# A change to a kernel

A Trainium2 kernel in Tile. Each change is traced through the code before it is run; then its result is given, and at the end why.

## The inputs

From the reference program:

~~~python
D_MODEL = 1024
BATCH = 1
SEQ = 2048
DEPTH = 1
N_META = 16
CHUNK = 64
N_PAD = CHUNK - N_META
DN_HEADS = 4
DN_DK = 128
DN_DV = 128
CONV_K = 4
GLA_HEADS = 4
GLA_DK = 64
GLA_DV = 128
GLA_RANK = 16
GLA_NORMALIZER = 16.0
D_FF = 4 * D_MODEL
EPS = 1e-6
DN_QK = DN_HEADS * DN_DK
DN_V = DN_HEADS * DN_DV
GLA_QK = GLA_HEADS * GLA_DK
GLA_V = GLA_HEADS * GLA_DV
MIX_WIDTH = DN_V + GLA_V
SPLITS = (DN_QK, DN_QK, DN_V, DN_V, DN_HEADS, DN_HEADS, GLA_QK, GLA_QK, GLA_V, GLA_V, GLA_RANK)
IN_WIDTH = DN_QK * 2 + DN_V * 2 + DN_HEADS * 2 + GLA_QK * 2 + GLA_V * 2 + GLA_RANK
kernel_name = "hymba_gdn_gla_hybrid"
_drawn_inputs = setup_inputs
def setup_inputs(seed: int = 0) -> dict:
    key = jax.random.key(seed)
    ks = jax.random.split(key, 20)
    f32 = jnp.float32
    x = jax.random.normal(ks[0], (BATCH, SEQ, D_MODEL), f32)
    meta_tokens = jax.random.normal(ks[1], (N_META, D_MODEL), f32)
    norm1_g = 1.0 + 0.02 * jax.random.normal(ks[2], (DEPTH, D_MODEL), f32)
    w_in = jax.random.normal(ks[3], (DEPTH, D_MODEL, IN_WIDTH), f32) * D_MODEL ** -0.5
    conv_w = jax.random.normal(ks[4], (DEPTH, CONV_K, 2 * DN_QK + DN_V), f32) * CONV_K ** -0.5
    a_log = jnp.log(jax.random.uniform(ks[5], (DEPTH, DN_HEADS), f32, 1.0, 16.0))
    dt = jnp.exp(jax.random.uniform(ks[6], (DEPTH, DN_HEADS), f32, math_log(0.001), math_log(0.1)))
    dt_bias = dt + jnp.log(-jnp.expm1(-dt))
    dn_norm_g = 1.0 + 0.02 * jax.random.normal(ks[7], (DEPTH, DN_DV), f32)
    gla_w2 = jax.random.normal(ks[8], (DEPTH, GLA_RANK, GLA_QK), f32) * GLA_RANK ** -0.5
    gla_b = 0.01 * jax.random.normal(ks[9], (DEPTH, GLA_QK), f32)
    gla_norm_g = 1.0 + 0.02 * jax.random.normal(ks[10], (DEPTH, GLA_DV), f32)
    w_out = jax.random.normal(ks[11], (DEPTH, MIX_WIDTH, D_MODEL), f32) * MIX_WIDTH ** -0.5
    norm2_g = 1.0 + 0.02 * jax.random.normal(ks[12], (DEPTH, D_MODEL), f32)
    w_up = jax.random.normal(ks[13], (DEPTH, D_MODEL, D_FF), f32) * D_MODEL ** -0.5
    w_down = jax.random.normal(ks[14], (DEPTH, D_FF, D_MODEL), f32) * D_FF ** -0.5
    final_norm_g = 1.0 + 0.02 * jax.random.normal(ks[15], (D_MODEL,), f32)
    return {"x": x, "meta_tokens": meta_tokens, "norm1_g": norm1_g, "w_in": w_in, "conv_w": conv_w,
            "a_log": a_log, "dt_bias": dt_bias, "dn_norm_g": dn_norm_g, "gla_w2": gla_w2, "gla_b": gla_b,
            "gla_norm_g": gla_norm_g, "w_out": w_out, "norm2_g": norm2_g, "w_up": w_up, "w_down": w_down,
            "final_norm_g": final_norm_g}
def setup_inputs(seed=0):
    import zlib
    import numpy as np
    out = dict(_drawn_inputs(seed))
    spreads = {}
    factors = {'dn_norm_g': 7.003,
     'gla_b': 8.0,
     'gla_norm_g': 6.291,
     'norm2_g': 3.431,
     'final_norm_g': 2.85}
    for name, (base, spread) in spreads.items():
        noise = np.random.default_rng([zlib.crc32(name.encode()), seed]).standard_normal(out[name].shape)
        drawn = base * np.exp(spread * noise) if base else spread * noise
        out[name] = __import__('jax').numpy.asarray(drawn.astype(out[name].dtype))
    for name, factor in factors.items():
        out[name] = (out[name] * factor).astype(out[name].dtype)
    return out
~~~

## The kernel

This version passes the check below. Parts that the changes do not touch are left out, as marked.

~~~python
from contextlib import ExitStack
import numpy as np
import concourse.bass as bass
import concourse.tile as tile
from concourse import mybir
from concourse._compat import with_exitstack
F32 = mybir.dt.float32
F32R = mybir.dt.float32r
I32 = mybir.dt.int32
AF = mybir.ActivationFunctionType
ALU = mybir.AluOpType
PSUM = bass.MemoryType.PSUM
DRAM = bass.MemoryType.DRAM
D = 1024
SEQ = 2048
NMETA = 16
EPS = 1e-6
TB = 512
NB = SEQ // TB
C = 128
NCH = SEQ // C
NK = D // 128
NTOK = 390
NEG = -1.0e30
HP = 300
SH = 2.0**-24
_x = (np.cos(np.pi * (np.arange(4000) + 0.5) / 4000) + 1) / 2
LOG1P = [
    float(c)
    for c in np.polynomial.Chebyshev.fit(_x, np.log1p(_x) / _x, 9, domain=[0, 1])
    .convert(kind=np.polynomial.Polynomial)
    .coef
]
@with_exitstack
def hybrid_kernel(ctx: ExitStack, tc: tile.TileContext, I: dict, out: bass.AP):
    nc = tc.nc
    V, A, G, T = nc.vector, nc.scalar, nc.gpsimd, nc.tensor
    cp = ctx.enter_context(tc.tile_pool(name="const", bufs=1))
    dp = ctx.enter_context(tc.tile_pool(name="scratch", bufs=1, space=DRAM))
    mmp = ctx.enter_context(tc.tile_pool(name="mmp", bufs=4, space=PSUM))
    wp = ctx.enter_context(tc.tile_pool(name="wts", bufs=2))
    wk = ctx.enter_context(tc.tile_pool(name="work", bufs=2))
    def const(name, shape, src=None, dt=F32):
        t = cp.tile(shape, dt, name=name)
        if src is not None:
            nc.sync.dma_start(out=t, in_=src)
        return t
    ident = const("ident", [128, 128])
    ones = const("ones", [128, 128])
    G.memset(ones, 1.0)
    def mm(name):
        return mmp.tile([128, 512], F32, name=name, tag="mm")
    def h4(t):
        return t.rearrange("p (h c) -> p h c", h=4)
    def t512(name):
        return wk.tile([128, 512], F32, name=name, tag="t512", bufs=4)
    def k4(name, q=wk):
        return q.tile([128, D], F32, name=name, tag="k4", bufs=4)
    def av(name, dt=F32, q=wk):
        return q.tile([128, TB + 4], dt, name=name, tag="av", bufs=8)
    def act(name, q=wk):
        hi = q.tile([128, TB], F32R, name=f"{name}h", tag="ah", bufs=8)
        lo = q.tile([128, TB], F32R, name=f"{name}l", tag="al", bufs=8)
        return hi, lo
    def rsqrt(pool, name, ss, p, n, scale, eps, r=None):
        u = pool.tile([128, n], F32, name=f"{name}_u", tag=f"rsu{n}")
        V.tensor_scalar(out=u[:p], in0=ss, scalar1=scale, scalar2=eps, op0=ALU.mult, op1=ALU.add)
        if r is None:
            r = pool.tile([128, n], F32, name=f"{name}_r", tag=f"rsr{n}")
        G.tensor_tensor(out=r[:p], in0=u[:p], in1=mhalf[:p, 0:n], op=ALU.pow)
        return r
    mhalf = const("mhalf", [128, 16])
    G.memset(mhalf, -0.5)
    def wchunk(src, n, q=wp, eng=V):
        raw = wp.tile([128, 2, 512], F32, name="wraw", tag="wr", bufs=3)
        nc.sync.dma_start(out=raw[:, :, 0:n], in_=src)
        hi = q.tile([128, 2, 512], F32R, name="whi", tag="wh")
        lo = q.tile([128, 2, 512], F32R, name="wlo", tag="wl")
        with tc.high_priority(offset=HP):
            A.copy(out=hi[:, :, 0:n], in_=raw[:, :, 0:n])
            eng.tensor_tensor(
                out=lo[:, :, 0:n], in0=raw[:, :, 0:n], in1=hi[:, :, 0:n].bitcast(F32), op=ALU.subtract
            )
        return raw, hi, lo
    def split(src, hi, lo, scale=None):
        if scale is None:
            A.copy(out=hi, in_=src)
            V.tensor_tensor(out=lo, in0=src, in1=hi.bitcast(F32), op=ALU.subtract)
        else:
            A.activation(out=hi, in_=src, func=AF.Copy, scale=scale)
            V.scalar_tensor_tensor(out=lo, in0=src, scalar=scale, in1=hi.bitcast(F32), op0=ALU.mult, op1=ALU.subtract)
    def mm3(o, a, b, first, last):
        (ah, al), (bh, bl) = a, b
        T.matmul(o, lhsT=ah, rhs=bh, start=first, stop=False)
        T.matmul(o, lhsT=ah, rhs=bl, start=False, stop=False)
        T.matmul(o, lhsT=al, rhs=bh, start=False, stop=last)
    qkv_d = [dp.tile([128, 12, TB], F32, name=f"qkv_d{b}") for b in range(NB)]
    gv_d = [dp.tile([4, 128, 512], F32, name=f"gv_d{b}") for b in range(NB)]
    gate_d = [dp.tile([4, 128, 1024], F32, name=f"gate_d{b}") for b in range(NB)]
    gla_d = [dp.tile([128, 6, TB], F32, name=f"gla_d{b}") for b in range(NB)]
    gcr_d = [dp.tile([16, 128], F32, name=f"gcr_d{b}") for b in range(NB)]
    gcm_d = dp.tile([4, NMETA], F32, name="gcm_d")
    mix_d = [dp.tile([128, 8, TB], F32, name=f"mix_d{b}") for b in range(NB)]
    scan = ctx.enter_context(ExitStack())
    bps = scan.enter_context(tc.tile_pool(name="bps", bufs=4, space=PSUM))
    bp = scan.enter_context(tc.tile_pool(name="scan", bufs=1))
    def ps(name):
        return bps.tile([128, 512], F32, name=name, tag="ps")
    tri = bp.tile([128, 128], F32, name="tri")
    madd = bp.tile([128, 128], F32, name="madd")
    mint = bp.tile([128, 128], I32, name="mint")
    beta = [bp.tile([128, 4, 4], F32, name=f"beta{b}") for b in range(NB)]
    gct = [bp.tile([128, 4, 4], F32, name=f"gct{b}") for b in range(NB)]
    beta_m = bp.tile([NMETA, 1, 4], F32, name="beta_m")
    gct_m = bp.tile([NMETA, 1, 4], F32, name="gct_m")
    S = bp.tile([128, 4, 128], F32, name="S")
    Sg = bp.tile([128, 4, 128], F32, name="Sg")
    G.memset(Sg, 0.0)
    kqv_m = bp.tile([128, 12, NMETA], F32, name="kqv_m")
    gla_m = bp.tile([128, 4, NMETA], F32, name="gla_m")
    gv_m = bp.tile([NMETA, 512], F32, name="gv_m")
    def phase_a(b, kc, late=None):
        convw, tails, g1, ealog, dtb, w2, gb, rmask = kc
        meta = b == 0
        def log1p(e, p, shape, tag):
            q = t512("l1p") if shape == [512] else wk.tile([128] + shape, F32, name="l1p", tag=tag)
            V.tensor_scalar(out=q[:p], in0=e, scalar1=LOG1P[-1], scalar2=None, op0=ALU.mult)
            for ck in LOG1P[-2::-1]:
                yield False
                V.scalar_tensor_tensor(out=q[:p], in0=q[:p], scalar=ck, in1=e, op0=ALU.add, op1=ALU.mult)
            return q
        hT = {}
        def normless(k):
            if k not in hT:
                xk = t512("xk")
                nc.sync.dma_start(out=xk, in_=I["xT"][b, k])
                hT[k] = act("h")
                split(xk, *hT[k], g1[:, k : k + 1])
            return hT[k]
        rt = wk.tile([128, 4], F32, name="rt", tag="rt")
        rb = wk.tile([128, 512], F32, name="rb", tag="rb", bufs=1)
        if meta:
            hm = wk.tile([128, NK, 32], F32, name="hm", tag="hm", bufs=1)
            G.memset(hm, 0.0)
            nc.sync.dma_start(out=hm[:, :, 0:NMETA], in_=I["metaT"])
            V.tensor_tensor(
                out=hm[:, :, 0:NMETA], in0=hm[:, :, 0:NMETA], in1=g1.unsqueeze(2).broadcast_to([128, NK, NMETA]), op=ALU.mult
            )
            eq = wk.tile([128, 2, NMETA], F32, name="eq", tag="eq", bufs=1)
        def stats():
            if late is not None:
                late(0)
            ss = wk.tile([128, 4], F32, name="ss", tag="ss")
            for t in range(4):
                xt = k4("xt")
                r0 = b * TB + t * 128
                nc.sync.dma_start(out=xt, in_=I["x"][r0 : r0 + 128, :])
                A.activation(out=xt, in_=xt, func=AF.Square, accum_out=ss[:, t : t + 1])
            rsqrt(wk, "n1", ss, 128, 4, 1.0 / D, EPS, rt)
            pb = mm("rstd_bc")
            for t in range(4):
                dg = wk.tile([128, 128], F32, name="dg", tag="dg")
                G.tensor_scalar(out=dg, in0=ident, scalar1=rt[:, t : t + 1], scalar2=None, op0=ALU.mult)
                T.matmul(pb[:, t * 128 : (t + 1) * 128], lhsT=ones, rhs=dg, start=True, stop=True)
            A.copy(out=rb, in_=pb)
            if meta:
                xm = k4("xm")
                G.memset(xm, 0.0)
                for q in range(4):
                    nc.sync.dma_start(out=xm[32 * q : 32 * q + NMETA, :], in_=I["meta"])
                ssm = wk.tile([128, 1], F32, name="ssm", tag="ssm", bufs=1)
                A.activation(out=xm, in_=xm, func=AF.Square, accum_out=ssm)
                rm = rsqrt(wk, "n1m", ssm, 128, 1, 1.0 / D, EPS)
                for half in range(2):
                    c0 = 64 * half
                    V.tensor_tensor(
                        out=eq[:, half, :], in0=ident[:, c0 : c0 + NMETA], in1=ident[:, c0 + 32 : c0 + 32 + NMETA], op=ALU.add
                    )
                V.tensor_scalar(out=eq, in0=eq, scalar1=rm, scalar2=None, op0=ALU.mult)
        stages = []
        def step(between):
            for job in list(stages):
                if between or not job[1]:
                    job[1] = next(job[0], None)
                    if job[1] is None:
                        stages.remove(job)
        def group(src, n, chan, evac, on_done, meta_n=0, on_meta=None, mid=None):
            banks = [mm("pa") for _ in range(4)]
            pm = ps("pmeta") if meta_n else None
            mh = meta_n // 2
            for kk in range(4):
                raw, wh, wl = wchunk(src[kk], n, eng=G if kk in (1, 2) else V)
                for j in range(4):
                    for k2 in range(2):
                        k = 2 * kk + k2
                        js = slice(j * 128, (j + 1) * 128)
                        h = normless(k)
                        w = (wh[:, k2, 0:n], wl[:, k2, 0:n])
                        if chan:
                            mm3(banks[j], [x[:, js] for x in w], h, k == 0, k == NK - 1)
                        else:
                            mm3(banks[j][:, 0:n], [x[:, js] for x in h], w, k == 0, k == NK - 1)
                step(False)
                for q in range(4 if meta_n else 0):
                    half, k2 = divmod(q, 2)
                    T.matmul(
                        pm[32 * q : 32 * q + 32, 0:mh],
                        lhsT=hm[:, 2 * kk + k2, :],
                        rhs=raw[:, k2, half * mh : (half + 1) * mh],
                        start=kk == 0,
                        stop=kk == 3,
                    )
            if mid is not None:
                mid()
            if meta_n:
                sb = k4("msb")
                V.tensor_copy(out=sb[:, 0:mh], in_=pm[:, 0:mh])
                po = ps("pmeta2")
                if chan:
                    for j in range(4):
                        c0 = j % 2 * 128
                        T.matmul(
                            po[:, j * NMETA : (j + 1) * NMETA], lhsT=sb[:, c0 : c0 + 128], rhs=eq[:, j // 2, :], start=True, stop=True
                        )
                else:
                    for half in range(2):
                        T.matmul(po[0:NMETA, half * mh : (half + 1) * mh], lhsT=eq[:, half, :], rhs=sb[:, 0:mh], start=True, stop=True)
                on_meta(po)
            st = [evac(j, banks[j]) for j in range(4)]
            step(True)
            for j in range(4):
                on_done(j, st[j])
        def scalars(sm, p, nt, bt, gc, gcr):
            w = [128, nt, 4]
            def tl(name):
                return wk.tile(w, F32, name=name, tag="sm4", bufs=8)
# ... lines 237 to 246 left out
            V.tensor_scalar(out=g[:p], in0=g[:p], scalar1=-1.0, scalar2=None, op0=ALU.mult)
            yield True
            pg = mm("pgc")
            n = nt * 4
            T.matmul(pg[:p, 0:n], lhsT=tri[:p, :p], rhs=g[:p].rearrange("p a b -> p (a b)"), start=True, stop=True)
            V.tensor_copy(out=gc[:p].rearrange("p a b -> p (a b)"), in_=pg[:p, 0:n])
            yield True
            pr = mm("pgr")
            T.transpose(pr[0:n, 0:p], gc[:p].rearrange("p a b -> p (a b)"), ident[:p, :p])
            row = wk.tile([16, 128], F32, name="gcrow", tag="gcrow", bufs=1)
            V.tensor_copy(out=row[0:n, 0:p], in_=pr[0:n, 0:p])
            nc.sync.dma_start(out=gcr, in_=row[0:n, 0:p])
        def gla_decay(sm, p, nt, dst, done=None):
            n = nt * p
            yield True
            pt = mm("pglr")
            for t in range(nt):
                T.transpose(pt[0:16, t * 128 : t * 128 + p], sm[:p, t, 8:24], ident[:p, :p])
            glrT = k4("glrT")[0:16]
            A.copy(out=glrT[:, 0:n], in_=pt[0:16, 0:n])
            for j in range(2):
                yield True
                px = mm("pgla")
                T.matmul(px[:, 0:n], lhsT=w2[:, j * 128 : (j + 1) * 128], rhs=glrT[:, 0:n], start=True, stop=True)
                x = t512("glx")
                V.tensor_scalar(out=x[:, 0:n], in0=px[:, 0:n], scalar1=gb[:, j : j + 1], scalar2=None, op0=ALU.add)
                e = t512("gle")
                A.activation(out=e[:, 0:n], in_=x[:, 0:n], func=AF.Abs)
                A.activation(out=e[:, 0:n], in_=e[:, 0:n], func=AF.Exp, scale=-1.0)
                l = yield from log1p(e[:, 0:n], 128, [512] if n == 512 else [n], f"l1p_{n}")
                V.scalar_tensor_tensor(out=x[:, 0:n], in0=x[:, 0:n], scalar=0.0, in1=l[:, 0:n], op0=ALU.min, op1=ALU.subtract)
                V.tensor_tensor_scan(out=dst[j], data0=rmask[:, 0:n], data1=x[:, 0:n], initial=0.0, op0=ALU.mult, op1=ALU.add)
            if done is not None:
                done()
        sm = wk.tile([128, 4, 24], F32, name="sm", tag="sm")
        def evac_tok(t, pt):
            st = av("tok")
            A.activation(out=st[:, 0:NTOK], in_=pt[:, 0:NTOK], func=AF.Copy, scale=rt[:, t : t + 1])
            return st
        def gate_piece(y, t, c0, n):
            th = t512("gth")
            A.activation(out=th[:, 0:n], in_=y, func=AF.Tanh, scale=0.5)
            V.scalar_tensor_tensor(out=th[:, 0:n], in0=th[:, 0:n], scalar=1.0, in1=y, op0=ALU.add, op1=ALU.mult)
            nc.sync.dma_start(out=gate_d[b][t][:, c0 : c0 + n], in_=th[:, 0:n])
        def done_t0(t, st):
            V.tensor_copy(out=sm[:, t, :], in_=st[:, 0:24])
            nc.sync.dma_start(out=gv_d[b][t][:, 0:366], in_=st[:, 24:NTOK])
        def decays():
            bb = k4("bb").rearrange("p (j c) -> p j c", j=2)
            jobs = [
                scalars(sm, 128, 4, beta[b], gct[b], gcr_d[b]),
                gla_decay(sm, 128, 4, [bb[:, 0, :], bb[:, 1, :]], lambda: nc.sync.dma_start(out=gla_d[b][:, 4:6, :], in_=bb)),
            ]
            if meta:
                jobs.append(scalars(smm, NMETA, 1, beta_m, gct_m, gcm_d))
                jobs.append(gla_decay(smm, NMETA, 1, [gla_m[:, 2, :], gla_m[:, 3, :]]))
            stages.extend([g, next(g)] for g in jobs)
        def done_t1(t, st):
            nc.sync.dma_start(out=gv_d[b][t][:, 366:512], in_=st[:, 0:146])
            gate_piece(st[:, 146:NTOK], t, 0, 244)
        def meta_t0(pm):
            V.tensor_copy(out=smm[:NMETA, 0, :], in_=pm[:NMETA, 0:24])
            V.tensor_copy(out=gv_m[:, 0:366], in_=pm[:NMETA, 24:390])
        def meta_t1(pm):
            V.tensor_copy(out=gv_m[:, 366:512], in_=pm[:NMETA, 0:146])
        def evac_g(j, pt):
            st = av("gqk")
            V.scalar_tensor_tensor(out=st[:, 0:TB], in0=pt, scalar=0.125 if j < 2 else 1.0, in1=rb, op0=ALU.mult, op1=ALU.mult)
            return st
        def done_g(j, st):
            nc.sync.dma_start(out=gla_d[b][:, j, :], in_=st[:, 0:TB])
        def meta_g(pm):
            V.tensor_copy(out=gla_m[:, 0:2, :], in_=pm[:, 2 * NMETA : 4 * NMETA].rearrange("p (a b) -> p a b", a=2))
        def conv_group(i):
            def meta_c(pm):
                V.tensor_copy(
                    out=raw_m[:, 4 * i : 4 * i + 4, 3:], in_=pm[:, 0 : 4 * NMETA].rearrange("p (a b) -> p a b", a=4)
                )
                V.tensor_copy(out=tails[:, 4 * i : 4 * i + 4, :], in_=raw_m[:, 4 * i : 4 * i + 4, NMETA:])
                y = wk.tile([128, 4, NMETA], F32, name="ym", tag="ym")
                z = wk.tile([128, 4, NMETA], F32, name="zm", tag="zm")
                for q in range(4):
                    o = y if q == 0 else z
                    V.tensor_tensor(
                        out=o,
                        in0=raw_m[:, 4 * i : 4 * i + 4, q : q + NMETA],
                        in1=convw[:, 4 * i : 4 * i + 4, q : q + 1].broadcast_to([128, 4, NMETA]),
                        op=ALU.mult,
                    )
                    if q:
                        V.tensor_tensor(out=y, in0=y, in1=z, op=ALU.add)
                A.activation(out=z, in_=y, func=AF.Tanh, scale=0.5)
                V.scalar_tensor_tensor(
                    out=kqv_m[:, 4 * i : 4 * i + 4, :], in0=z, scalar=1.0, in1=y, op0=ALU.add, op1=ALU.mult
                )
            def evac_c(j, pt):
                raw = av("craw")
                V.tensor_tensor(out=raw[:, 3 : TB + 3], in0=pt, in1=rb, op=ALU.mult)
                return raw
            def done_c(j, raw):
                m = 4 * i + j
                V.tensor_copy(out=raw[:, 0:3], in_=tails[:, m, :])
                V.tensor_copy(out=tails[:, m, :], in_=raw[:, TB : TB + 3])
                y = t512("cy")
                A.activation(out=y, in_=raw[:, 0:TB], func=AF.Copy, scale=convw[:, m, 0:1])
                for q in range(1, 4):
                    V.scalar_tensor_tensor(
                        out=y, in0=raw[:, q : q + TB], scalar=convw[:, m, q : q + 1], in1=y, op0=ALU.mult, op1=ALU.add
                    )
                th = t512("cth")
                A.activation(out=th, in_=y, func=AF.Tanh, scale=0.5)
                V.scalar_tensor_tensor(out=y, in0=th, scalar=1.0, in1=y, op0=ALU.add, op1=ALU.mult)
                nc.sync.dma_start(out=qkv_d[b][:, m, :], in_=y)
            group(I["wch"][i], 512, True, evac_c, done_c, 512 if meta else 0, meta_c)
        if meta:
            smm = wk.tile([128, 1, 24], F32, name="smm", tag="smm", bufs=1)
            raw_m = wk.tile([128, 12, NMETA + 3], F32, name="raw_m", tag="raw_m", bufs=1)
            G.memset(raw_m, 0.0)
        group(I["wtk"][0], NTOK, False, evac_tok, done_t0, NTOK if meta else 0, meta_t0, stats)
        if late is not None:
            late(1)
        decays()
        for i in range(3):
            conv_group(i)
        if late is not None:
            late(2)
        group(I["wch"][3], 512, True, evac_g, done_g, 512 if meta else 0, meta_g)
        group(I["wtk"][1], NTOK, False, evac_tok, done_t1, 146 if meta else 0, meta_t1)
        group(I["wtk"][2], NTOK, False, evac_tok, lambda t, st: gate_piece(st[:, 0:NTOK], t, 244, NTOK))
        group(I["wtk"][3], NTOK, False, evac_tok, lambda t, st: gate_piece(st[:, 0:NTOK], t, 634, NTOK))
        assert not stages
    def b2k(name, tag, bufs, dt=F32):
        return bp.tile([128, 4, 128], dt, name=name, tag=tag, bufs=bufs)
    ATs = [bp.tile([128, 4, 128], F32, name=f"AT{i}") for i in range(1)]
    V4s = [bp.tile([128, 4, 128], F32, name=f"V4{i}") for i in range(2)]
    for t in ATs + V4s:
        G.memset(t, 0.0)
    def bc4(a, n, p=128):
        return a.unsqueeze(2).broadcast_to([p, 4, n])
    def dn_pre(c):
        p = C if c is not None else NMETA
        r = {}
        gcb = b2k("gcb", "gcb", 2)
        if c is not None:
            b, t = divmod(c, 4)
            kqv = bp.tile([128, 12, 128], F32, name="kqv", tag="kqv", bufs=2)
# ... lines 393 to 402 left out
        ss = bp.tile([128, 8], F32, name="ss8", tag="ss8", bufs=2)
        sq = b2k("sq", "tmp", 6)
# ... lines 405 to 416 left out
        nkh = bp.tile([128, 4], F32, name="nkh", tag="nkh", bufs=2)
        V.tensor_scalar(out=nkh[:p], in0=ss[:p, 0:4], scalar1=0.5, scalar2=2 * EPS, op0=ALU.mult, op1=ALU.add)
        V.tensor_tensor(out=nkh[:p], in0=nkh[:p], in1=rk[:p, 0:4], op=ALU.mult)
        brk2 = bp.tile([128, 4], F32, name="brk2", tag="brk2", bufs=3)
        V.tensor_tensor(out=brk2[:p], in0=rk[:p, 0:4], in1=rk[:p, 0:4], op=ALU.mult)
        V.tensor_tensor(out=brk2[:p], in0=brk2[:p], in1=bt[:p], op=ALU.mult)
        nbrk2 = bp.tile([128, 4], F32, name="nbrk2", tag="nbrk2", bufs=2)
        V.tensor_scalar(out=nbrk2[:p], in0=brk2[:p], scalar1=-1.0, scalar2=None, op0=ALU.mult)
        if c is not None:
            rq = bp.tile([128, 4], F32, name="rq", tag="rq", bufs=3)
            V.tensor_scalar(out=rq, in0=rk[:, 4:8], scalar1=float(128**-0.5), scalar2=None, op0=ALU.mult)
            r["rq"] = rq
        ngc = bp.tile([128, 4], F32, name="ngc", tag="ngc", bufs=2)
        V.tensor_scalar(out=ngc[:p], in0=gc[:p], scalar1=-1.0, scalar2=None, op0=ALU.mult)
        egd = bp.tile([128, 4], F32, name="egd", tag="egd", bufs=2)
        V.tensor_tensor(out=egd[:p], in0=gcb[:p, :, p - 1], in1=ngc[:p], op=ALU.add)
        A.activation(out=egd[:p], in_=egd[:p], func=AF.Exp)
        kdt = b2k("kdt", "kdt", 2)
        V.tensor_tensor(out=kdt[:p], in0=h4(pk)[:p], in1=bc4(egd[:p], 128, p), op=ALU.mult)
# ... lines 436 to 439 left out
        V.tensor_tensor(out=nkv[:p], in0=h4(pv)[:p], in1=bc4(nkh[:p], 128, p), op=ALU.mult)
# ... lines 441 to 449 left out
        U = b2k("U", "U", 2)
# ... lines 451 to 463 left out
    def dn_inverse(rs, vts):
        meta = rs[0]["c"] is None
        nq = 1 if meta else 4
        w = NMETA if meta else 32
        L = 4 * nq * len(rs)
        name = "m" if meta else str(rs[0]["c"])
        d1 = dp.tile([L, w, w], F32, name=f"inv_u{name}")
        d2 = dp.tile([L, w, w], F32, name=f"inv_v{name}")
# ... lines 472 to 476 left out
        v = bp.tile([32, 1024], F32, name="inv_v", tag="inv_v", bufs=1)
        tm = bp.tile([32, 256], F32, name="inv_t", tag="inv_t", bufs=1)
# ... lines 479 to 536 left out
    def post(po, scale, gate, mix):
        sq = b2k("sq", "tmp", 6)
        ms = bp.tile([128, 4], F32, name="ms", tag="ms", bufs=2)
# ... lines 540 to 552 left out
        p, c, kqv, gcb, brk2, vt = r["p"], r["c"], r["kqv"], r["gcb"], r["brk2"], r["V"]
        rr = r["nkv"]
        egc = b2k("egc", "tmp", 6)
        A.activation(out=egc[:, :, 0:p], in_=gcb[:, :, 0:p], func=AF.Exp)
# ... lines 557 to 565 left out
        py = ps("py")
# ... lines 567 to 569 left out
        V.tensor_tensor(out=vs[:p], in0=h4(py)[:p], in1=bc4(brk2[:p], 128, p), op=ALU.mult)
# ... lines 571 to 587 left out
    NRM = 1.0 / 16.0
    def gla_meta():
        n = NMETA
        kd = bp.tile([128, 2, 192], F32, name="kd", tag="kd", bufs=1)
        bv = gla_m[:, 2:4, :]
        V.tensor_tensor(out=kd[:, :, 0:n], in0=bv[:, :, n - 1 : n].broadcast_to([128, 2, n]), in1=bv, op=ALU.subtract)
        A.activation(out=kd[:, :, 0:n], in_=kd[:, :, 0:n], func=AF.Exp, scale=NRM)
        V.tensor_tensor(out=kd[:, :, 0:n], in0=kd[:, :, 0:n], in1=gla_m[:, 0:2, :], op=ALU.mult)
        pt = ps("pkd")
        for j in range(2):
            T.transpose(pt[:n, j * 128 : (j + 1) * 128], kd[:, j, 0:n], ident)
        kdt = bp.tile([128, 2, 128], F32, name="gkdt", tag="gkdt", bufs=1)
        A.copy(out=kdt[:n], in_=pt[:n, 0:256].rearrange("p (a b) -> p a b", a=2))
# ... lines 601 to 613 left out
    def gla(c, gate, mix):
        b, t = divmod(c, 4)
        gl = bp.tile([128, 6, 128], F32, name="gl", tag="gl", bufs=1)
        nc.sync.dma_start(out=gl, in_=gla_d[b][:, :, t * 128 : (t + 1) * 128])
        gv = bp.tile([128, 512], F32, name="gv", tag="gv", bufs=1)
        nc.sync.dma_start(out=gv, in_=gv_d[b][t])
        def c64(x):
            return x.rearrange("p j (n c) -> p j n c", c=64)
        def t1k(name):
            return bp.tile([128, 2, 128], F32, name=name, tag="g1k", bufs=4)
# ... lines 624 to 626 left out
        V.tensor_tensor(out=c64(dq), in0=b4, in1=b4[:, :, :, 32:33].broadcast_to([128, 2, 2, 64]), op=ALU.subtract)
        qi = bp.tile([128, 2, 128], F32, name="qi", tag="qi", bufs=1)
        ki = bp.tile([128, 2, 128], F32, name="ki", tag="ki", bufs=1)
        A.activation(out=qi, in_=dq, func=AF.Exp, scale=NRM)
        A.activation(out=ki, in_=dq, func=AF.Exp, scale=-NRM)
        V.tensor_tensor(out=qi, in0=qi, in1=gl[:, 0:2, :], op=ALU.mult)
        V.tensor_tensor(out=ki, in0=ki, in1=gl[:, 2:4, :], op=ALU.mult)
        eb = t1k("eb")
        A.activation(out=eb, in_=bv, func=AF.Exp, scale=NRM)
        dl = t1k("dl")
        V.tensor_tensor(out=c64(dl), in0=b4[:, :, :, 63:64].broadcast_to([128, 2, 2, 64]), in1=b4, op=ALU.subtract)
        A.activation(out=dl, in_=dl, func=AF.Exp, scale=NRM)
        qg = bp.tile([128, 2, 192], F32, name="gqg", tag="gqg", bufs=1)
        kd = bp.tile([128, 2, 192], F32, name="kd", tag="kd", bufs=1)
# ... lines 641 to 643 left out
        ga = bp.tile([128, 2], F32, name="gall", tag="gall", bufs=2)
        V.tensor_tensor(out=ga, in0=eb[:, :, 63], in1=eb[:, :, 127], op=ALU.mult)
# ... lines 646 to 648 left out
        at = ATs[0]
# ... lines 650 to 668 left out
        pt = ps("pkd")
        for j in range(2):
            T.transpose(pt[:, j * 128 : (j + 1) * 128], kd[:, j, 64:192], ident)
        kdt = bp.tile([128, 2, 128], F32, name="gkdt", tag="gkdt", bufs=1)
        A.copy(out=kdt, in_=pt[:, 0:256].rearrange("p (a b) -> p a b", a=2))
# ... lines 674 to 699 left out
    def scan_meta():
        r = dn_pre(None)
        dn_inverse([r], [V4s[0]])
        dn_rec(r, None, None, True)
        gla_meta()
    late_mix = []
    after = []
    def run_after():
        while after:
            after.pop(0)()
    def flush_mix(keep=0):
        while len(late_mix) > keep:
            c, i, mix = late_mix.pop(0)
            b, t = divmod(c, 4)
            pm = ps("pmix")
            for h in range(4):
                T.transpose(h4(pm)[:, h, :], mix[:, h, :], ident)
            mt = b2k("mixt", "tmp", 6)
            A.copy(out=mt, in_=h4(pm))
            nc.sync.dma_start(out=mix_d[b][:, 4 * i : 4 * i + 4, t * 128 : (t + 1) * 128], in_=mt)
    def scan_pair(c0):
        rs = [dn_pre(c0), dn_pre(c0 + 1)]
        run_after()
        flush_mix()
        dn_inverse(rs, V4s)
        for r in rs:
            c = r["c"]
            b, t = divmod(c, 4)
            for i in (1, 0):
# ... lines 729 to 738 left out
                late_mix.append((c, i, mix))
        if c0 + 2 == NCH:
            flush_mix()
    def phase_c(b0, pools, bank, kc, tail=None):
        g2, fg, gain = kc
        nh = len(pools)
        acc, xp = [], []
        for i, q in enumerate(pools):
            pairs = [k4("acc", q).rearrange("p (k t) -> p k t", k=2) for _ in range(4)]
            for j, t in enumerate(pairs):
                nc.sync.dma_start(out=t, in_=I["xT"][b0 + i, 2 * j : 2 * j + 2].rearrange("k p t -> p k t"))
            xp.append(pairs)
            acc.append([pairs[k // 2][:, k % 2, :] for k in range(NK)])
        mx = [[] for _ in pools]
        for i, q in enumerate(pools):
            for k in range(NK):
                m = tail.tile([128, 512], F32, name="mixk", tag="mixk", bufs=4) if tail else t512("mixk")
                nc.sync.dma_start(out=m, in_=mix_d[b0 + i][:, k, :])
                o = act("mx", q)
                split(m, *o, gain[:, k // 4 : k // 4 + 1])
                mx[i].append(o)
        def products(chunks, mov):
            banks = [[bank("pc") for _ in pools] for _ in range(4)]
            last = len(chunks) - 1
            for c, src in enumerate(chunks):
                _, wh, wl = wchunk(src, 512)
                for j in range(4):
                    js = slice(j * 128, (j + 1) * 128)
                    for i in range(nh):
                        for k2 in range(2):
                            w = (wh[:, k2, js], wl[:, k2, js])
                            mm3(banks[j][i], w, mov[i][2 * c + k2], c == 0 and k2 == 0, c == last and k2 == 1)
            return banks
        def square_sum(tot, x, first, eng=G):
            if first:
                A.activation(out=tot, in_=x, func=AF.Square)
                return
            sq = t512("sqk")[:, 0 : x.shape[-1]]
            A.activation(out=sq, in_=x, func=AF.Square)
            eng.tensor_tensor(out=tot, in0=tot, in1=sq, op=ALU.add)
        h2 = [[] for _ in pools]
        tot = [q.tile([128, 512], F32, name="tot", tag="tot", bufs=1) for q in pools]
        for half in range(2):
            banks = products([I["wo"][half, kk] for kk in range(4)], mx)
            for j in range(4):
                k = 4 * half + j
                for i, q in enumerate(pools):
                    x = acc[i][k]
                    V.tensor_tensor(out=x, in0=x, in1=banks[j][i], op=ALU.add)
                    o = act("h2", q)
                    split(x, *o, g2[:, k : k + 1])
                    h2[i].append(o)
                    square_sum(tot[i], x, k == 0)
        vb = []
        def norm():
            for i, q in enumerate(pools):
                pv = bank("pv")
                T.matmul(pv, lhsT=ones, rhs=tot[i], start=True, stop=True)
                v = q.tile([128, 512], F32, name="vb", tag="rb", bufs=1)
                vb.append(v)
                V.tensor_scalar(out=v, in0=pv, scalar1=SH / D, scalar2=SH * EPS, op0=ALU.mult, op1=ALU.add)
                for k in range(NK):
                    G.tensor_tensor(out=acc[i][k], in0=acc[i][k], in1=v, op=ALU.mult)
                V.scalar_tensor_tensor(out=tot[i], in0=v, scalar=EPS * D / 128, in1=v, op0=ALU.mult, op1=ALU.mult)
        def finish(i, c0, n, more=()):
            cs = slice(c0, c0 + n)
            nt = n // 128
            terms = [tot[i][:, cs], *more]
            pf = [bank("pf") for _ in range(nt if more else 1)]
            u = wk.tile([128, 4], F32, name="n3_u", tag="rsu4")
            for x in terms:
                for t in range(nt):
                    o = pf[t][:, 0:1] if more else pf[0][:, t : t + 1]
                    T.matmul(o, lhsT=x[:, t * 128 : (t + 1) * 128], rhs=ones[:, 0:1], start=x is terms[0], stop=x is terms[-1])
            f = wk.tile([128, 4], F32, name="n3_r", tag="rsr4")
            w = 1 if more else nt
# ... lines 815 to 819 left out
            for t in range(nt):
                dg = wk.tile([128, 128], F32, name="dg", tag="dg")
# ... lines 822 to 840 left out
        for g in range(8):
# ... lines 842 to 888 left out
            with tc.high_priority(offset=HP):
                for _ in late:
                    pass
        if tail is None:
            after.append(lambda: [None for i in range(nh) for _ in finish(i, 0, TB)])
    def small(name, shape, src=None):
        t = wk.tile(shape, F32, name=name, bufs=1)
        if src is not None:
            nc.sync.dma_start(out=t, in_=src)
        return t
    g1 = small("g1", [128, NK], I["g1"])
    ealog = small("ealog", [128, 4])
    dtb = small("dtb", [128, 4])
    w2 = small("w2", [16, 256])
    gb = small("gb", [128, 2])
    convw = small("convw", [128, 12, 4])
    tails = small("tails", [128, 12, 3])
    rmask = small("rmask", [128, 512])
    g2 = small("g2", [128, NK])
    gain = small("gain", [128, 2])
    fg = small("fg", [128, NK])
    def late_consts(part):
        if part == 0:
            nc.sync.dma_start(out=ident, in_=I["ident"])
        elif part == 1:
            for t, k in ((tri, "tri"), (convw, "convw"), (w2, "w2"), (gb, "gb")):
                nc.sync.dma_start(out=t, in_=I[k])
            for t, k in ((ealog, "alog"), (dtb, "dtb"), (rmask, "rmask")):
                nc.sync.dma_start(out=t, in_=I[k].broadcast_to(list(t.shape)))
            A.activation(out=ealog, in_=ealog, func=AF.Exp)
        else:
            for t, k in ((madd, "madd"), (mint, "mint"), (g2, "g2"), (gain, "gain"), (fg, "fg")):
# ... lines 921 to 941 left out
    with tc.tile_pool(name="work2", bufs=2) as wk2, tc.tile_pool(name="mm2", bufs=4, space=PSUM) as mmp2:
        turn = [0]
        def bank(name):
            turn[0] ^= 1
            return mm(name) if turn[0] else mmp2.tile([128, 512], F32, name=name, tag="mm")
# ... lines 947 to 951 left out
    def tiles(w, groups):
        n = w.shape[1] // groups
        return c(w.reshape(-1, 2, 128, n, groups).transpose(3, 0, 2, 1, 4))
# ... lines 955 to 963 left out
        "wtk": tiles(np.concatenate([sm, glr, gv, dz, gr], axis=1), NTOK),
# ... lines 965 to 983 left out
def build(arrays):
    import concourse.bacc as bacc
    nc = bacc.Bacc("TRN2", target_bir_lowering=False, num_devices=1)
    ins = {
        k: nc.dram_tensor(f"in_{k}_dram", v.shape, mybir.dt.from_np(v.dtype), kind="ExternalInput").ap()
        for k, v in arrays.items()
    }
    out = nc.dram_tensor("out_0_dram", (D, SEQ), F32, kind="ExternalOutput").ap()
    with tile.TileContext(nc, schedule_with_timeline_sim=True) as tc:
        hybrid_kernel(tc, ins, out)
    return nc
def kernel(**inputs):
    from concourse.bass_utils import run_bass_kernel_spmd
    arrays = _layout(inputs)
    nc = build(arrays)
    r = run_bass_kernel_spmd(nc, [{f"in_{k}_dram": v for k, v in arrays.items()}], core_ids=[0])
    return np.ascontiguousarray(r.results[0]["out_0_dram"].reshape(D, SEQ).T).reshape(1, SEQ, D)
~~~

## The check

Each version is built for the chip and then run in the instruction-level simulator with its race detector on. The run must end, and the outputs must be finite and agree with the reference within bounds. A version can fail by a data race, a semaphore race, a deadlock, NaN or inf, wrong values, a read of memory that it has not written, or a refusal by the build. The simulator fills memory that was never written with NaN and refuses most reads of bytes that still belong to an earlier tile. Tile gives a tile its slot at its first write; tiles of one tag take their slots in the order in which the code first writes them, while other ready work may be reordered; a deadlock over slots is found when the kernel is built. The race detector takes semaphore waits and drains, with what follows from them, as order. Queue order serves between TensorE's matmuls and transposes, except in the row-tile case below; on another engine it does not order a compute instruction's write after an earlier compute instruction's read, whatever the distance. It also counts as data races, when nothing orders them, two engines on one PSUM bank and 32-partition quadrant, reads included; two matmuls from different row tiles of one tiling mode into one bank and quadrant; and two Pool instructions in which different Q7 cores both read or both write the same 16 partitions, the cores being counted from each operand's start partition. A wait on an engine's compute instruction covers its earlier compute instructions. Most reads of SBUF or PSUM bytes last written under another tensor's name are refused, padding included.

## Change 1, to the kernel above

~~~diff
--- before.py
+++ after.py
@@ -31,6 +31,12 @@
     .convert(kind=np.polynomial.Polynomial)
     .coef
 ]
+_roots = np.roots(LOG1P[::-1])
+LR = float(_roots[np.abs(_roots.imag) < 1e-9].real[0])
+LA = [float(-z.real) for z in _roots if z.imag > 1e-9]
+LB = [float(z.imag**2) for z in _roots if z.imag > 1e-9]
+LC = LOG1P[-1]
+assert len(LA) == 4 and LC < 0
 @with_exitstack
 def hybrid_kernel(ctx: ExitStack, tc: tile.TileContext, I: dict, out: bass.AP):
     nc = tc.nc
@@ -57,7 +63,7 @@
     def k4(name, q=wk):
         return q.tile([128, D], F32, name=name, tag="k4", bufs=4)
     def av(name, dt=F32, q=wk):
-        return q.tile([128, TB + 4], dt, name=name, tag="av", bufs=8)
+        return q.tile([128, TB + 4 if q is wk else TB], dt, name=name, tag="av", bufs=8)
     def act(name, q=wk):
         hi = q.tile([128, TB], F32R, name=f"{name}h", tag="ah", bufs=8)
         lo = q.tile([128, TB], F32R, name=f"{name}l", tag="al", bufs=8)
@@ -71,6 +77,10 @@
         return r
     mhalf = const("mhalf", [128, 16])
     G.memset(mhalf, -0.5)
+    lsc = [(-LC) ** 0.5, 1.0, 1.0, 1.0]
+    lbias = const("lbias", [128, 4])
+    for i in range(4):
+        G.memset(lbias[:, i : i + 1], lsc[i] * LA[i])
     def wchunk(src, n, q=wp, eng=V):
         raw = wp.tile([128, 2, 512], F32, name="wraw", tag="wr", bufs=3)
         nc.sync.dma_start(out=raw[:, :, 0:n], in_=src)
@@ -119,26 +129,47 @@
     kqv_m = bp.tile([128, 12, NMETA], F32, name="kqv_m")
     gla_m = bp.tile([128, 4, NMETA], F32, name="gla_m")
     gv_m = bp.tile([NMETA, 512], F32, name="gv_m")
+    norms = {}
+    def stats(b):
+        rt = wk.tile([128, 4], F32, name="rt", tag="rt")
+        rb = wk.tile([128, 512], F32, name="rb", tag="rb")
+        ss = wk.tile([128, 4], F32, name="ss", tag="ss")
+        for t in range(4):
+            xt = k4("xt")
+            r0 = b * TB + t * 128
+            nc.sync.dma_start(out=xt, in_=I["x"][r0 : r0 + 128, :])
+            A.activation(out=xt, in_=xt, func=AF.Square, accum_out=ss[:, t : t + 1])
+        rsqrt(wk, "n1", ss, 128, 4, 1.0 / D, EPS, rt)
+        pb = mm("rstd_bc")
+        for t in range(4):
+            dg = wk.tile([128, 128], F32, name="dg", tag="dg")
+            G.tensor_scalar(out=dg, in0=ident, scalar1=rt[:, t : t + 1], scalar2=None, op0=ALU.mult)
+            T.matmul(pb[:, t * 128 : (t + 1) * 128], lhsT=ones, rhs=dg, start=True, stop=True)
+        A.copy(out=rb, in_=pb)
+        norms[b] = rt, rb
     def phase_a(b, kc, late=None):
         convw, tails, g1, ealog, dtb, w2, gb, rmask = kc
         meta = b == 0
+        told, tnew = tails[b % 2], tails[(b + 1) % 2]
         def log1p(e, p, shape, tag):
-            q = t512("l1p") if shape == [512] else wk.tile([128] + shape, F32, name="l1p", tag=tag)
+            q = wk.tile([128] + shape, F32, name="l1p", tag=tag)
             V.tensor_scalar(out=q[:p], in0=e, scalar1=LOG1P[-1], scalar2=None, op0=ALU.mult)
             for ck in LOG1P[-2::-1]:
                 yield False
                 V.scalar_tensor_tensor(out=q[:p], in0=q[:p], scalar=ck, in1=e, op0=ALU.add, op1=ALU.mult)
             return q
         hT = {}
-        def normless(k):
+        def moving(k):
             if k not in hT:
                 xk = t512("xk")
                 nc.sync.dma_start(out=xk, in_=I["xT"][b, k])
                 hT[k] = act("h")
-                split(xk, *hT[k], g1[:, k : k + 1])
+                if meta:
+                    split(xk, *hT[k], g1[:, k : k + 1])
+                else:
+                    V.scalar_tensor_tensor(out=xk, in0=xk, scalar=g1[:, k : k + 1], in1=norms[b][1], op0=ALU.mult, op1=ALU.mult)
+                    split(xk, *hT[k])
             return hT[k]
-        rt = wk.tile([128, 4], F32, name="rt", tag="rt")
-        rb = wk.tile([128, 512], F32, name="rb", tag="rb", bufs=1)
         if meta:
             hm = wk.tile([128, NK, 32], F32, name="hm", tag="hm", bufs=1)
             G.memset(hm, 0.0)
@@ -147,36 +178,22 @@
                 out=hm[:, :, 0:NMETA], in0=hm[:, :, 0:NMETA], in1=g1.unsqueeze(2).broadcast_to([128, NK, NMETA]), op=ALU.mult
             )
             eq = wk.tile([128, 2, NMETA], F32, name="eq", tag="eq", bufs=1)
-        def stats():
-            if late is not None:
-                late(0)
-            ss = wk.tile([128, 4], F32, name="ss", tag="ss")
-            for t in range(4):
-                xt = k4("xt")
-                r0 = b * TB + t * 128
-                nc.sync.dma_start(out=xt, in_=I["x"][r0 : r0 + 128, :])
-                A.activation(out=xt, in_=xt, func=AF.Square, accum_out=ss[:, t : t + 1])
-            rsqrt(wk, "n1", ss, 128, 4, 1.0 / D, EPS, rt)
-            pb = mm("rstd_bc")
-            for t in range(4):
-                dg = wk.tile([128, 128], F32, name="dg", tag="dg")
-                G.tensor_scalar(out=dg, in0=ident, scalar1=rt[:, t : t + 1], scalar2=None, op0=ALU.mult)
-                T.matmul(pb[:, t * 128 : (t + 1) * 128], lhsT=ones, rhs=dg, start=True, stop=True)
-            A.copy(out=rb, in_=pb)
-            if meta:
-                xm = k4("xm")
-                G.memset(xm, 0.0)
-                for q in range(4):
-                    nc.sync.dma_start(out=xm[32 * q : 32 * q + NMETA, :], in_=I["meta"])
-                ssm = wk.tile([128, 1], F32, name="ssm", tag="ssm", bufs=1)
-                A.activation(out=xm, in_=xm, func=AF.Square, accum_out=ssm)
-                rm = rsqrt(wk, "n1m", ssm, 128, 1, 1.0 / D, EPS)
-                for half in range(2):
-                    c0 = 64 * half
-                    V.tensor_tensor(
-                        out=eq[:, half, :], in0=ident[:, c0 : c0 + NMETA], in1=ident[:, c0 + 32 : c0 + 32 + NMETA], op=ALU.add
-                    )
-                V.tensor_scalar(out=eq, in0=eq, scalar1=rm, scalar2=None, op0=ALU.mult)
+        def first_stats():
+            late(0)
+            stats(0)
+            xm = k4("xm")
+            G.memset(xm, 0.0)
+            for q in range(4):
+                nc.sync.dma_start(out=xm[32 * q : 32 * q + NMETA, :], in_=I["meta"])
+            ssm = wk.tile([128, 1], F32, name="ssm", tag="ssm", bufs=1)
+            A.activation(out=xm, in_=xm, func=AF.Square, accum_out=ssm)
+            rm = rsqrt(wk, "n1m", ssm, 128, 1, 1.0 / D, EPS)
+            for half in range(2):
+                c0 = 64 * half
+                V.tensor_tensor(
+                    out=eq[:, half, :], in0=ident[:, c0 : c0 + NMETA], in1=ident[:, c0 + 32 : c0 + 32 + NMETA], op=ALU.add
+                )
+            V.tensor_scalar(out=eq, in0=eq, scalar1=rm, scalar2=None, op0=ALU.mult)
         stages = []
         def step(between):
             for job in list(stages):
@@ -194,7 +211,7 @@
                     for k2 in range(2):
                         k = 2 * kk + k2
                         js = slice(j * 128, (j + 1) * 128)
-                        h = normless(k)
+                        h = moving(k)
                         w = (wh[:, k2, 0:n], wl[:, k2, 0:n])
                         if chan:
                             mm3(banks[j], [x[:, js] for x in w], h, k == 0, k == NK - 1)
@@ -258,6 +275,8 @@
             nc.sync.dma_start(out=gcr, in_=row[0:n, 0:p])
         def gla_decay(sm, p, nt, dst, done=None):
             n = nt * p
+            def tl(name):
+                return t512(name) if n == TB else wk.tile([128, n], F32, name=name, tag="glm", bufs=3)
             yield True
             pt = mm("pglr")
             for t in range(nt):
@@ -268,20 +287,28 @@
                 yield True
                 px = mm("pgla")
                 T.matmul(px[:, 0:n], lhsT=w2[:, j * 128 : (j + 1) * 128], rhs=glrT[:, 0:n], start=True, stop=True)
-                x = t512("glx")
-                V.tensor_scalar(out=x[:, 0:n], in0=px[:, 0:n], scalar1=gb[:, j : j + 1], scalar2=None, op0=ALU.add)
-                e = t512("gle")
-                A.activation(out=e[:, 0:n], in_=x[:, 0:n], func=AF.Abs)
-                A.activation(out=e[:, 0:n], in_=e[:, 0:n], func=AF.Exp, scale=-1.0)
-                l = yield from log1p(e[:, 0:n], 128, [512] if n == 512 else [n], f"l1p_{n}")
-                V.scalar_tensor_tensor(out=x[:, 0:n], in0=x[:, 0:n], scalar=0.0, in1=l[:, 0:n], op0=ALU.min, op1=ALU.subtract)
-                V.tensor_tensor_scan(out=dst[j], data0=rmask[:, 0:n], data1=x[:, 0:n], initial=0.0, op0=ALU.mult, op1=ALU.add)
+                x = dst[j]
+                V.tensor_scalar(out=x, in0=px[:, 0:n], scalar1=gb[:, j : j + 1], scalar2=None, op0=ALU.add)
+                e, y = tl("gle"), tl("gly")
+                A.activation(out=e, in_=x, func=AF.Abs)
+                A.activation(out=e, in_=e, func=AF.Exp, scale=-1.0)
+                V.scalar_tensor_tensor(out=y, in0=e, scalar=-LR, in1=e, op0=ALU.add, op1=ALU.mult)
+                for i in range(4):
+                    yield False
+                    sq = tl("gls")
+                    A.activation(out=sq, in_=e, func=AF.Square, scale=lsc[i], bias=lbias[:, i : i + 1])
+                    V.scalar_tensor_tensor(out=y, in0=sq, scalar=lsc[i] ** 2 * LB[i], in1=y, op0=ALU.add, op1=ALU.mult)
+                V.scalar_tensor_tensor(out=y, in0=x, scalar=0.0, in1=y, op0=ALU.min, op1=ALU.add)
+                V.tensor_tensor_scan(out=x, data0=rmask[:, 0:n], data1=y, initial=0.0, op0=ALU.mult, op1=ALU.add)
             if done is not None:
                 done()
         sm = wk.tile([128, 4, 24], F32, name="sm", tag="sm")
         def evac_tok(t, pt):
             st = av("tok")
-            A.activation(out=st[:, 0:NTOK], in_=pt[:, 0:NTOK], func=AF.Copy, scale=rt[:, t : t + 1])
+            if meta:
+                A.activation(out=st[:, 0:NTOK], in_=pt[:, 0:NTOK], func=AF.Copy, scale=norms[0][0][:, t : t + 1])
+            else:
+                A.copy(out=st[:, 0:NTOK], in_=pt[:, 0:NTOK])
             return st
         def gate_piece(y, t, c0, n):
             th = t512("gth")
@@ -311,7 +338,11 @@
             V.tensor_copy(out=gv_m[:, 366:512], in_=pm[:NMETA, 0:146])
         def evac_g(j, pt):
             st = av("gqk")
-            V.scalar_tensor_tensor(out=st[:, 0:TB], in0=pt, scalar=0.125 if j < 2 else 1.0, in1=rb, op0=ALU.mult, op1=ALU.mult)
+            scale = 0.125 if j < 2 else 1.0
+            if meta:
+                V.scalar_tensor_tensor(out=st[:, 0:TB], in0=pt, scalar=scale, in1=norms[0][1], op0=ALU.mult, op1=ALU.mult)
+            else:
+                A.activation(out=st[:, 0:TB], in_=pt, func=AF.Copy, scale=scale)
             return st
         def done_g(j, st):
             nc.sync.dma_start(out=gla_d[b][:, j, :], in_=st[:, 0:TB])
@@ -322,7 +353,7 @@
                 V.tensor_copy(
                     out=raw_m[:, 4 * i : 4 * i + 4, 3:], in_=pm[:, 0 : 4 * NMETA].rearrange("p (a b) -> p a b", a=4)
                 )
-                V.tensor_copy(out=tails[:, 4 * i : 4 * i + 4, :], in_=raw_m[:, 4 * i : 4 * i + 4, NMETA:])
+                V.tensor_copy(out=told[:, 4 * i : 4 * i + 4, :], in_=raw_m[:, 4 * i : 4 * i + 4, NMETA:])
                 y = wk.tile([128, 4, NMETA], F32, name="ym", tag="ym")
                 z = wk.tile([128, 4, NMETA], F32, name="zm", tag="zm")
                 for q in range(4):
@@ -341,12 +372,16 @@
                 )
             def evac_c(j, pt):
                 raw = av("craw")
-                V.tensor_tensor(out=raw[:, 3 : TB + 3], in0=pt, in1=rb, op=ALU.mult)
+                if meta:
+                    V.tensor_tensor(out=raw[:, 3 : TB + 3], in0=pt, in1=norms[0][1], op=ALU.mult)
+                else:
+                    A.copy(out=raw[:, 3 : TB + 3], in_=pt)
                 return raw
             def done_c(j, raw):
                 m = 4 * i + j
-                V.tensor_copy(out=raw[:, 0:3], in_=tails[:, m, :])
-                V.tensor_copy(out=tails[:, m, :], in_=raw[:, TB : TB + 3])
+                G.tensor_copy(out=raw[:, 0:3], in_=told[:, m, :])
+                if b + 1 < NB:
+                    G.tensor_copy(out=tnew[:, m, :], in_=raw[:, TB : TB + 3])
                 y = t512("cy")
                 A.activation(out=y, in_=raw[:, 0:TB], func=AF.Copy, scale=convw[:, m, 0:1])
                 for q in range(1, 4):
@@ -362,7 +397,7 @@
             smm = wk.tile([128, 1, 24], F32, name="smm", tag="smm", bufs=1)
             raw_m = wk.tile([128, 12, NMETA + 3], F32, name="raw_m", tag="raw_m", bufs=1)
             G.memset(raw_m, 0.0)
-        group(I["wtk"][0], NTOK, False, evac_tok, done_t0, NTOK if meta else 0, meta_t0, stats)
+        group(I["wtk"][0], NTOK, False, evac_tok, done_t0, NTOK if meta else 0, meta_t0, first_stats if meta else None)
         if late is not None:
             late(1)
         decays()
@@ -371,6 +406,8 @@
         if late is not None:
             late(2)
         group(I["wch"][3], 512, True, evac_g, done_g, 512 if meta else 0, meta_g)
+        if b + 1 < NB:
+            stats(b + 1)
         group(I["wtk"][1], NTOK, False, evac_tok, done_t1, 146 if meta else 0, meta_t1)
         group(I["wtk"][2], NTOK, False, evac_tok, lambda t, st: gate_piece(st[:, 0:NTOK], t, 244, NTOK))
         group(I["wtk"][3], NTOK, False, evac_tok, lambda t, st: gate_piece(st[:, 0:NTOK], t, 634, NTOK))
@@ -752,7 +789,7 @@
         mx = [[] for _ in pools]
         for i, q in enumerate(pools):
             for k in range(NK):
-                m = tail.tile([128, 512], F32, name="mixk", tag="mixk", bufs=4) if tail else t512("mixk")
+                m = tail.tile([128, 512], F32, name="mixk", tag="mixk", bufs=3) if tail else t512("mixk")
                 nc.sync.dma_start(out=m, in_=mix_d[b0 + i][:, k, :])
                 o = act("mx", q)
                 split(m, *o, gain[:, k // 4 : k // 4 + 1])
@@ -794,7 +831,7 @@
             for i, q in enumerate(pools):
                 pv = bank("pv")
                 T.matmul(pv, lhsT=ones, rhs=tot[i], start=True, stop=True)
-                v = q.tile([128, 512], F32, name="vb", tag="rb", bufs=1)
+                v = q.tile([128, 512], F32, name="vb", tag="rb", bufs=2 if q is wk else 1)
                 vb.append(v)
                 V.tensor_scalar(out=v, in0=pv, scalar1=SH / D, scalar2=SH * EPS, op0=ALU.mult, op1=ALU.add)
                 for k in range(NK):
@@ -902,7 +939,7 @@
     w2 = small("w2", [16, 256])
     gb = small("gb", [128, 2])
     convw = small("convw", [128, 12, 4])
-    tails = small("tails", [128, 12, 3])
+    tails = [small(f"tails{i}", [128, 12, 3]) for i in range(2)]
     rmask = small("rmask", [128, 512])
     g2 = small("g2", [128, NK])
     gain = small("gain", [128, 2])
~~~

### Trace

**1. Hunks in order.**
- - Module: `LR`, `LA`, `LB` from the roots of `LOG1P`, `LC` its leading coefficient, and an assert.
- `av`: width 516 only for `wk`, otherwise 512.
- `lbias`: const [128,4], Pool memsets.
- `stats(b)`: hoisted and stores `norms[b]`; tag `rb` goes to 2 slots.
- `log1p`: always uses its own tag. `moving` replaces `normless` and applies rstd for b>0. `first_stats` is block 0's `mid`.
- `gla_decay`: factored polynomial, x built in `dst[j]`, tag `glm` (3 slots) for meta, else `t512`.
- `evac_tok`, `evac_g`, `evac_c`: plain copies for b>0.
- `tails`: two buffers, copies moved to Pool, last block skips `tnew`.
- `stats(b + 1)` after `wch[3]`; tail `mixk` 4→3; `vb` 2 slots on `wk`.

**2. The polynomial.** Old: q = c9·e, then nine times (q+ck)·e, giving P(e)·e ≈ log1p(e), then `min(x,0) - l`. New: y = (e−LR)·e, then four factors. With `lsc[0]` = sqrt(−LC), the first factor is (−LC)·((e+LA)²+LB); the others have scale 1. The product is −LC·e·(e−LR)·Π = −log1p(e). The last line uses `op1=ALU.add`, so the sign agrees.

Is the assert safe? Degree 9 is odd, so at least one root is real. The coefficients of log1p(x)/x alternate in sign, so a negative leading coefficient is expected. Its singularity at −1 puts the roots near an ellipse with foci 0 and 1 that crosses the axis at −1 and about 2; P is large and positive towards −1 and goes to +∞ beyond, so the one real root is expected near 2. Four pairs follow on that estimate. On e in [0,1] no factor nearly cancels, so the fp32 error stays at a few ulp.

**3. Operands of the new activations.** `A.activation(out=sq, in_=e, func=AF.Square, scale=lsc[i], bias=lbias[:, i : i + 1])`: a per-partition [128,1] bias is an ordinary ScalarE operand. All four columns of `lbias` are memset before any use. Legal and written.

**4. Yields and stages.** A `gla_decay` job starts at True. After conv0, `step(True)` writes `glrT`. After conv1 it writes px, x, e, y and yields False. The four `step(False)` of conv2 run i=0..3; the fourth also runs the scan and yields True for j=1. conv2's `step(True)` starts j=1, and the four steps of `wch[3]` finish it and call `done`. The job is shorter than before, so it cannot newly trip `assert not stages`. The `scalars` yields are partly left out, but its printed ones and `log1p`'s yields are unchanged.

**5. Do held tiles starve `t512` (4 slots)?** e and y are held from conv1's `step(True)` through conv2. Then `done_c` takes `cy` and `cth` in the remaining two slots, each pair freed by its own ScalarE, VectorE and DMA work. `gls` needs one slot, freed by the next VectorE instruction. The old code held three (glx, gle, l1p) at once, so pressure falls. Meta: e, y and one `gls` fill the three `glm` slots; each `gls` is released by its own product, and the next takes it. No cycle.

**6. `bb` first written earlier.** `bb` is k4 (4 slots), now first written by the `tensor_scalar` after conv1, held until `done` in `wch[3]`. Meanwhile k4 gets `msb` in conv2 and `wch[3]`, each released after `pmeta2`. The four `xt` of `stats(b+1)` come after the point where `bb`'s DMA is issued, so a wait there ends. In `gla_m`, columns 2 and 3 are now scratch and then the scan result; `gla_meta` is issued later.

**7. PSUM of `stats`.** In block 0 `rstd_bc` asks for an `mm` slot while four `pa` banks are live. The evacuation there needs only `rt`, not `rb`, so banks can free before `pb` is written; this order is the same as in the old `mid`. For later blocks, `stats(b+1)` comes after `evac_g` on all four banks, so slots free without it.

**8. `rb` and `rt` lifetimes.** Block 0 reads `norms[0][1]` to `evac_g`; `stats(1)` writes the other slot. Block 1 reads `norms[1][1]` only in its first group through `moving`, and `stats(2)` takes the slot of block 0. `rt` of block 0 is read until `wtk[3]`; the tag has two buffers and `stats(1)` takes the second, while `stats(2)` comes after block 0's reads. `vb` in `wk` uses the same tag with the same count. If `phase_c` falls between blocks, one slot holds `rb` of the next block and one `vb`; `vb` is last read in `norm` on the printed lines. The order of those calls is left out.

**9. Values for b>0.** `moving` forms xT·g1·rstd: `rb` holds rstd per token along the free axis in every partition, from `ones` times diag(rt), and xT is channel by token. Both orientations (tokens stationary or moving) then need no later scale. `evac_g` keeps 0.125 for j<2. Conv raw values stay normalised, as the meta tail in `told` is through `eq`. Block 0 keeps the deferred form, since its `h` is not scaled. Nothing is scaled twice or missed.

**10. Tails on Pool.** b=0: `told`=tails[0], written by `meta_c` for rows 4i..4i+3 before `done_c` of the same group; `tnew`=tails[1]. b=1: swapped. b=3 reads tails[1], written in b=2. Each row is written before it is read.

Is the Pool write of tails[0][m] in b=1 ordered after the Pool read in b=0? Queue order does not serve for that. The b=0 read's output `raw[:,0:3]` is read by ScalarE's `cy`, which waits on Pool. The b=1 write reads `raw[:, TB : TB + 3]`, written by a ScalarE `A.copy` later on that strictly FIFO queue, so its wait covers the earlier `cy`. The chain closes. All operands start at partition 0, so each Q7 core keeps its own 16 partitions, and no PSUM operand reaches Pool.

**11. Reads of `raw`.** Columns 0–2 come from Pool, 3–514 from the evacuation; the widest read ends at 515. Column 515 stays unread.

**12. `av` at width 512 and space.** Users of `av` with another pool are in left-out lines; the printed consumers in `phase_c` work with 512 columns. Growth is about 2 KiB for `rb` plus a few hundred bytes; in the tail, `mixk` returns 2 KiB and `av` 256 bytes. Totals cannot be formed from the printed code. Three `mixk` slots each feed one `split` and then free.

**13. Weighing.** No fault was found. The riskiest new access is the Pool tail write over an earlier Pool read, closed by the ScalarE chain through `raw`; unseen space totals remain the main doubt. The forecast is a pass.

Verdict before the run: it passes the check (chance of passing: 83 in 100).

### Result

The version passed the check. It also gave the right result on a Trainium2 chip.

## Why change 1 passed

A near version deadlocked:

~~~text
DeadlockException: Deadlock detected!
Tile cy_891 (needed by I-892, InstActivation from kernel.py::384) is waiting for a slot of tag 't512' of pool 'work' (bufs=4); all of that tag's slots are held by gle_873, gle_884, gly_874, gly_885.
Tile gqk_1384 (needed by I-1385, InstTensorScalarPtr from kernel.py::341) is waiting for a slot of tag 'av' of pool 'work' (bufs=8); all of that tag's slots are held by craw_1122, craw_1124, craw_1126, craw_1128, craw_859, craw_861, craw_863, craw_865.
Tile wraw_1637 (needed by I-1638, InstDMACopy from kernel.py::86) is waiting for a slot of tag 'wr' of pool 'wts' (bufs=3); all of that tag's slots are held by wraw_1501, wraw_1535, wraw_1607.
[cut]
~~~

From that version to this one:

~~~diff
--- before.py
+++ after.py
@@ -64,5 +64,5 @@
         return q.tile([128, D], F32, name=name, tag="k4", bufs=4)
     def av(name, dt=F32, q=wk):
-        return q.tile([128, TB + 4], dt, name=name, tag="av", bufs=8)
+        return q.tile([128, TB + 4 if q is wk else TB], dt, name=name, tag="av", bufs=8)
     def act(name, q=wk):
         hi = q.tile([128, TB], F32R, name=f"{name}h", tag="ah", bufs=8)
@@ -276,4 +276,6 @@
         def gla_decay(sm, p, nt, dst, done=None):
             n = nt * p
+            def tl(name):
+                return t512(name) if n == TB else wk.tile([128, n], F32, name=name, tag="glm", bufs=3)
             yield True
             pt = mm("pglr")
@@ -288,5 +290,5 @@
                 x = dst[j]
                 V.tensor_scalar(out=x, in0=px[:, 0:n], scalar1=gb[:, j : j + 1], scalar2=None, op0=ALU.add)
-                e, y = t512("gle")[:, 0:n], t512("gly")[:, 0:n]
+                e, y = tl("gle"), tl("gly")
                 A.activation(out=e, in_=x, func=AF.Abs)
                 A.activation(out=e, in_=e, func=AF.Exp, scale=-1.0)
@@ -294,5 +296,5 @@
                 for i in range(4):
                     yield False
-                    sq = t512("gls")[:, 0:n]
+                    sq = tl("gls")
                     A.activation(out=sq, in_=e, func=AF.Square, scale=lsc[i], bias=lbias[:, i : i + 1])
                     V.scalar_tensor_tensor(out=y, in0=sq, scalar=lsc[i] ** 2 * LB[i], in1=y, op0=ALU.add, op1=ALU.mult)
~~~

The place most easily broken is tag `t512`, with `bufs=4`. In block 0 `decays()` queues two `gla_decay` jobs, one with n = 512 and one with n = 16. The same `step(True)` after conv group 1 starts both. Each job then keeps `e` and `y` across its `yield False` steps, and both need a fresh `gls` later.

`return t512(name) if n == TB else wk.tile([128, n], F32, name=name, tag="glm", bufs=3)` keeps the meta job out of `t512`. Two `t512` tiles stay held, leaving two for `cy`, `cth` and `gls`. The meta job's `e`, `y` and one `gls` fit its three `glm` slots.

The near version wrote `e, y = t512("gle")[:, 0:n], t512("gly")[:, 0:n]` for both jobs. Its message shows the four slots held by `gle_873`, `gle_884`, `gly_874`, `gly_885`, with `cy_891` waiting. Those tiles are freed only through `gls`, which the code first writes after `cy`, and tiles of one tag are first written in code order (a stated rule of the check). That closes the cycle. The `av` and `wr` waits are likely knock-on.

The earlier kernel asked for five such tiles, but its `log1p` chain took no new slot, so the held ones could drain.

The trace in hindsight. Step 5 decided it: two held tiles, two free slots, three `glm`. Its remark "held three (glx, gle, l1p) at once, so pressure falls" holds for the tiles kept across yields, which fall from three to two for a full-width job, but it leaves out the two `t512` tiles of the old meta job and says nothing of the peak. One full-width job peaks at three before (`glx`, `gle`, `l1p`) and three after (`gle`, `gly`, `gls`), and the new one takes a fresh slot while holding two.

Step 6 counted only `msb` beside `bb`; two `glrT` tiles also hold `k4` during conv group 2, making exactly four, and `msb` still drains.

Step 13 named the Pool tail write as riskiest; the near run points at `t512`.

Step 2's root positions were an estimate, and steps 8 and 12 rested partly on left-out lines. The pass settles the assert, the values, the `rb` slots and the space.

To carry over. When generator jobs keep tiles across yields and later take a new tile of the same tag, count the held tiles of all jobs running together, and check that other users first written in between still find a slot.
